# A change to a kernel

A Trainium2 kernel in Tile for eight cores. Each change is traced through the code before it is run; then its result is given, and at the end why.

## The inputs

From the reference program:

~~~python
D_MODEL = 1024
BATCH = 1
SEQ = 256
DEPTH = 2
HEAD_DIM = 64
BLOCK_Q = 128
A_HEADS = 8
A_KV_HEADS = 2
A_WINDOW = 128
B_HEADS = 8
B_KV_HEADS = 2
CMP_LEN = 32
CMP_STRIDE = 16
CMP_HIDDEN = 256
SLC_BLOCK = 64
SLC_TOPN = 8
B_WINDOW = 256
N_ATT_HEADS = A_HEADS + B_HEADS
A_Q_W = A_HEADS * HEAD_DIM
A_KV_W = A_KV_HEADS * HEAD_DIM
B_Q_W = B_HEADS * HEAD_DIM
B_KV_W = B_KV_HEADS * HEAD_DIM
N_GATES = 3 * B_HEADS
IN_SPLITS = (A_Q_W, A_KV_W, A_KV_W, B_Q_W, B_KV_W, B_KV_W, B_KV_W, B_KV_W, B_KV_W, B_KV_W, N_GATES)
IN_PROJ_W = sum(IN_SPLITS)
ATT_W = N_ATT_HEADS * HEAD_DIM
GMLP_W = D_MODEL
GMLP_GROUPS = 8
GMLP_CHUNK = 128
D_FF = 2816
N_EXPERTS = 8
TOP_K = 2
D_FF_EXPERT = 3584
MOE_BLOCK = 256
DN_ALPHA = (2.0 * DEPTH) ** 0.25
DN_BETA = (8.0 * DEPTH) ** -0.25
LN_EPS = 1e-5
N_EVEN = (DEPTH + 1) // 2
N_ODD = DEPTH // 2
kernel_name = 'hybrid_swa_nsa_gmlp_moe_deepnorm'
~~~

The reference program's inputs, by name, type and shape, before any split over the cores:

~~~text
x: bfloat16 [1, 256, 1024]
att_w_in: bfloat16 [1, 1024, 2072]
att_sinks: bfloat16 [1, 8]
cmp_pe_k: bfloat16 [1, 32, 64]
cmp_wk1: bfloat16 [1, 2048, 256]
cmp_wk2: bfloat16 [1, 256, 64]
cmp_pe_v: bfloat16 [1, 32, 64]
cmp_wv1: bfloat16 [1, 2048, 256]
cmp_wv2: bfloat16 [1, 256, 64]
att_w_o: bfloat16 [1, 1024, 1024]
ffn_w_gate: bfloat16 [1, 1024, 2816]
ffn_w_up: bfloat16 [1, 1024, 2816]
ffn_w_down: bfloat16 [1, 2816, 1024]
gmlp_w_in: bfloat16 [1, 1024, 2048]
gmlp_ln_g: bfloat16 [1, 1024]
gmlp_ln_b: bfloat16 [1, 1024]
gmlp_w_s: bfloat16 [1, 8, 128, 128]
gmlp_b_s: bfloat16 [1, 8, 128]
gmlp_w_out: bfloat16 [1, 1024, 1024]
moe_w_router: bfloat16 [1, 1024, 8]
moe_w_gate: bfloat16 [1, 8, 1024, 3584]
moe_w_up: bfloat16 [1, 8, 1024, 3584]
moe_w_down: bfloat16 [1, 8, 3584, 1024]
ln_g: bfloat16 [2, 2, 1024]
ln_b: bfloat16 [2, 2, 1024]
~~~

## The kernel

This version passes the check below.

~~~python
import numpy as np
from concourse import mybir
import concourse.bass as bass
F32 = mybir.dt.float32
BF16 = mybir.dt.bfloat16
U32 = mybir.dt.uint32
ACT = mybir.ActivationFunctionType
ALU = mybir.AluOpType
AX = mybir.AxisListType
SYNC = mybir.DependencyInfo(mybir.DependencyClass.Sync, mybir.DependencyReason.DATA)
NOSYNC = mybir.DependencyInfo(mybir.DependencyClass.NoSync, mybir.DependencyReason.DATA)
GROUPS = [list(range(8))]
CORES = ("core_a", "core_b", "hbm")
ALPHA = float((2.0 * 2) ** 0.25)
EPS = 1e-5
BIG = 1e30
CAP = 96
def input_shard_spec():
    quarter = ("core_b", "hbm")
    return {
        "cmp_wk1": (None, None, quarter),
        "cmp_wv1": (None, None, quarter),
        "cmp_wk2": (None, quarter, None),
        "cmp_wv2": (None, quarter, None),
        "att_sinks": (None, CORES),
        "ffn_w_gate": (None, None, CORES),
        "ffn_w_up": (None, None, CORES),
        "ffn_w_down": (None, CORES, None),
        "gmlp_ln_g": (None, CORES),
        "gmlp_ln_b": (None, CORES),
        "gmlp_w_s": (None, CORES, None, None),
        "gmlp_b_s": (None, CORES, None),
        "gmlp_w_out": (None, CORES, None),
        "moe_w_gate": (None, CORES, None, None),
        "moe_w_up": (None, CORES, None, None),
        "moe_w_down": (None, CORES, None, None),
    }
def _tables():
    bf = mybir.dt.np(BF16) if hasattr(mybir.dt, "np") else None
    import ml_dtypes
    bf = ml_dtypes.bfloat16
    q = np.arange(128)[:, None]
    k = np.arange(128)[None, :]
    diag = np.where(k <= q, q - k, BIG)
    off_a = np.where(k > q, 128 + q - k, BIG)
    off_b = 128 + q - k
    w = np.arange(16)[None, :]
    cmps = []
    for j in range(2):
        d = (j * 128 + q) - (16 * w + 31)
        cmps.append(np.where((d >= 0) & (w < 15), d, BIG))
    dist = np.concatenate([off_a, diag, off_b, diag] + cmps, axis=1).astype(np.float32)
    ident = np.eye(128, dtype=np.float32)
    upper = (np.arange(128)[:, None] < np.arange(128)[None, :]).astype(np.float32)
    ones = np.ones((128, 128), np.float32)
    avg = np.full((128, 128), 1.0 / 1024, np.float32)
    iota = np.broadcast_to(np.arange(256, dtype=np.float32)[None, :], (128, 256))
    tril_t = (np.arange(128)[:, None] <= np.arange(128)[None, :]).astype(np.float32)
    cb = np.concatenate([ident, upper, ones, avg, iota, tril_t, dist], axis=1).astype(bf)
    n = np.arange(1, 17, dtype=np.float32)
    slopes = (2.0 ** (-8.0 * n / 16)).astype(np.float32)
    per_core = np.zeros((8, 128, 8), np.float32)
    t = np.arange(128)
    for c in range(8):
        per_core[c, :, 0] = -slopes[c]
        per_core[c, :, 1] = -slopes[8 + c]
        per_core[c, :, 2] = c
        per_core[c, :, 3] = (t >= 31)
        per_core[c, :, 4] = 1.0
        per_core[c, :, 5] = EPS
    return cb, per_core
def kernel(tc, ins, outs):
    nc = tc.nc
    out = outs[0]
    TE, VE, SE, GP, SP = nc.tensor, nc.vector, nc.scalar, nc.gpsimd, nc.sync
    cb_np, pc_np = _tables()
    cb_d = nc.inline_tensor(cb_np, name="cb_table")
    pc_d = nc.inline_tensor(pc_np, name="pc_table")
    NCB = cb_np.shape[1]
    pid = nc.partition_id()
    grp = pid // 4
    import contextlib
    stack = contextlib.ExitStack()
    perm = stack.enter_context(tc.tile_pool(name="perm", bufs=1))
    psum = stack.enter_context(tc.tile_pool(name="psum", bufs=1, space=bass.MemoryType.PSUM))
    xch = stack.enter_context(tc.tile_pool(name="xch", bufs=1))
    def T(pool, shape, dt, name, **kw):
        return pool.tile(shape, dt, name=name, tag=kw.pop("tag", name), **kw)
    def bank(name, shape=(128, 512), dt=F32, tag="b1", bufs=7):
        return psum.tile(list(shape), dt, name=name, tag=tag, bufs=bufs)
    cb = T(perm, [128, NCB], BF16, "cb")
    ident = cb[:, 0:128]
    upper = cb[:, 128:256]
    ones = cb[:, 256:384]
    avg = cb[:, 384:512]
    iota = cb[:, 512:768]
    trilT = cb[:, 768:896]
    dist0 = 896
    pc = T(perm, [128, 8], F32, "pc")
    nslA, nslB, pidf = pc[:, 0:1], pc[:, 1:2], pc[:, 2:3]
    epst = pc[:, 5:6]
    wg = T(perm, [128, 8, 3584], BF16, "wg")
    wu0 = T(perm, [128, 8, 2048], BF16, "wu0")
    early = tc.tile_pool(name="early", bufs=1)
    E = early.__enter__()
    fpool = tc.tile_pool(name="fpool", bufs=1, side="right")
    Fp = fpool.__enter__()
    x_sb = T(E, [128, 2, 1024], BF16, "x_sb")
    xin = ins["x"][0].rearrange("(j p) d -> p j d", j=2)
    SE.dma_start(out=cb[:, 0:256], in_=cb_d[:, 0:256])
    for j in range(2):
        SP.dma_start(out=x_sb[:, j], in_=xin[:, j])
    SE.dma_start(out=pc[:], in_=pc_d[bass.ds(pid, 1), :, :].rearrange("o p f -> p (o f)"))
    warm = T(perm, [128, 512], BF16, "warm")
    GP.memset(warm[:], 0.0)
    dmy = T(perm, [128, 2], F32, "dmy")
    SE.activation(dmy[:, 0:1], warm[:, 0:1], ACT.Exp)
    wps = psum.tile([128, 512], F32, name="wps", tag="wps", bufs=1)
    def warmup(n, after=None):
        for i in range(n):
            m = TE.matmul(wps[:], lhsT=warm[:, 0:128], rhs=warm[:], start=True, stop=True)
            if i == 0 and after is not None:
                tc.add_manual_dep(m.ins, after.ins.name, SYNC, reason="spread")
    warmup(10)
    vec = T(E, [66, 128], BF16, "vec")
    pev = T(E, [32, 128], BF16, "pev")
    GP.dma_start(out=pev[0:16], in_=ins["cmp_pe_k"][0].rearrange("(m two) h -> m (two h)", two=2))
    GP.dma_start(out=pev[16:32], in_=ins["cmp_pe_v"][0].rearrange("(m two) h -> m (two h)", two=2))
    sink = T(E, [128, 1], BF16, "sink")
    GP.dma_start(out=sink[:], in_=ins["att_sinks"][0:1, 0:1].to_broadcast([128, 1]))
    cw2 = T(E, [128, 64], BF16, "cw2")
    GP.dma_start(out=cw2[0:64], in_=ins["cmp_wk2"][0])
    GP.dma_start(out=cw2[64:128], in_=ins["cmp_wv2"][0])
    GP.dma_start(out=vec[0:32], in_=ins["ln_g"].rearrange("l i (c f) -> (l i c) f", f=128))
    GP.dma_start(out=vec[32:64], in_=ins["ln_b"].rearrange("l i (c f) -> (l i c) f", f=128))
    GP.dma_start(out=vec[64:65], in_=ins["gmlp_ln_g"][:, :])
    GP.dma_start(out=vec[65:66], in_=ins["gmlp_ln_b"][:, :])
    SE.dma_start(out=cb[:, 256:], in_=cb_d[:, 256:])
    w_in = T(E, [128, 8, 643], BF16, "w_in")
    wsrc = ins["att_w_in"][0].rearrange("(k p) n -> p k n", p=128)
    def wload(dst, src_off, width, dyn):
        SP.dma_start(out=w_in[:, :, dst : dst + width], in_=wsrc[:, :, bass.ds(dyn + src_off, width)])
    cw1 = T(E, [128, 2, 16, 64], BF16, "cw1")
    wload(0, 1408, 64, grp * 64)
    wload(64, 1280, 64, grp * 64)
    wload(128, 0, 64, pid * 64)
    wload(192, 768, 64, pid * 64)
    wload(256, 512, 64, grp * 64)
    wload(320, 1536, 64, grp * 64)
    wload(384, 1792, 64, grp * 64)
    SP.dma_start(out=cw1[:, 0], in_=ins["cmp_wk1"][0].rearrange("(m p) h -> p m h", p=128))
    SP.dma_start(out=cw1[:, 1], in_=ins["cmp_wv1"][0].rearrange("(m p) h -> p m h", p=128))
    wload(448, 640, 64, grp * 64)
    wload(512, 1664, 64, grp * 64)
    wload(576, 1920, 64, grp * 64)
    wload(640, 2048, 3, pid * 3)
    pf_prev = []
    pf_todo = []
    def pf(n, after=None):
        for i in range(min(n, len(pf_todo))):
            dst, src = pf_todo.pop(0)
            d = SP.dma_start(out=dst, in_=src)
            if pf_prev:
                tc.add_manual_dep(d.ins, pf_prev[-1].ins.name, NOSYNC, reason="load order")
            if i == 0 and after is not None:
                tc.add_manual_dep(d.ins, after.ins.name, SYNC, reason="keep the queue clear for the exchange")
            if len(pf_prev) >= 2:
                tc.add_manual_dep(d.ins, pf_prev[-2].ins.name, SYNC, reason="load window")
            pf_prev.append(d)
    mg = ins["moe_w_gate"][0, 0].rearrange("(k p) n -> p k n", p=128)
    mu = ins["moe_w_up"][0, 0].rearrange("(k p) n -> p k n", p=128)
    for f in range(14):
        sl = slice(f * 256, (f + 1) * 256)
        pf_todo.append((wg[:, :, sl], mg[:, :, sl]))
        if f < 8:
            pf_todo.append((wu0[:, :, sl], mu[:, :, sl]))
    wo = T(E, [128, 1024], BF16, "wo")
    fg = T(Fp, [128, 8, 352], BF16, "fg")
    fu = T(Fp, [128, 8, 352], BF16, "fu")
    fd = T(Fp, [128, 3, 1024], BF16, "fd")
    gw = T(Fp, [128, 8, 256], BF16, "gw")
    gwo = T(Fp, [128, 1024], BF16, "gwo")
    gsrc = ins["gmlp_w_in"][0].rearrange("(k p) n -> p k n", p=128)
    pf_todo[0:0] = [
        (wo[0:64], ins["att_w_o"][0, bass.ds(pid * 64, 64)]),
        (wo[64:128], ins["att_w_o"][0, bass.ds(pid * 64 + 512, 64)]),
        (fg[:], ins["ffn_w_gate"][0].rearrange("(k p) n -> p k n", p=128)),
        (fu[:], ins["ffn_w_up"][0].rearrange("(k p) n -> p k n", p=128)),
        (fd[:, 0:2], ins["ffn_w_down"][0, 0:256].rearrange("(k p) n -> p k n", p=128)),
        (fd[0:96, 2], ins["ffn_w_down"][0, 256:352]),
        (gw[:, :, 0:128], gsrc[:, :, bass.ds(pid * 128, 128)]),
        (gw[:, :, 128:256], gsrc[:, :, bass.ds(pid * 128 + 1024, 128)]),
        (gwo[:], ins["gmlp_w_out"][0]),
    ]
    pf(2)
    w_s = T(Fp, [128, 128], BF16, "w_s")
    SP.dma_start(out=w_s[:], in_=ins["gmlp_w_s"][0, 0])
    bs_row = T(Fp, [1, 128], BF16, "bs_row")
    SP.dma_start(out=bs_row[:], in_=ins["gmlp_b_s"][0])
    lb_row = T(Fp, [1, 128], BF16, "lb_row")
    SP.dma_start(out=lb_row[:], in_=ins["gmlp_ln_b"][:, :])
    wr = T(perm, [128, 8, 8], BF16, "wr")
    SP.dma_start(out=wr[:], in_=ins["moe_w_router"][0].rearrange("(k p) n -> p k n", p=128))
    order = tc.manual_schedule(engines={mybir.EngineType.PE, mybir.EngineType.DVE, mybir.EngineType.Activation})
    order.__enter__()
    def mm(o, l, r, start=True, stop=True, **kw):
        return TE.matmul(o, lhsT=l, rhs=r, start=start, stop=stop, **kw)
    xT = T(E, [128, 8, 2, 128], BF16, "xT")
    for j in range(2):
        tp = bank(f"xtp{j}", (128, 8, 128), BF16)
        for c in range(8):
            TE.transpose(tp[:, c], x_sb[:, j, c * 128 : (c + 1) * 128], ident)
        VE.tensor_copy(xT[:, 0:4, j], tp[:, 0:4])
        SE.copy(xT[:, 4:8, j], tp[:, 4:8])
    xTf = xT[:].rearrange("p c j t -> p c (j t)")
    pps = bank("pps", (128, 32), BF16)
    TE.transpose(pps[:], pev[:], ident[0:32, 0:32])
    peT = T(E, [128, 32], F32, "peT")
    VE.tensor_copy(peT[:], pps[:])
    peK, peV = peT[:, 0:16], peT[:, 16:32]
    biasA = T(E, [128, 256], F32, "biasA")
    biasB = T(E, [128, 288], F32, "biasB")
    VE.tensor_scalar(biasA[:], cb[:, dist0 : dist0 + 256], nslA, None, ALU.mult)
    VE.tensor_scalar(biasB[:], cb[:, dist0 + 256 : dist0 + 544], nslB, None, ALU.mult)
    pcv = [bank(f"pcv{h}", (128, 256)) for h in range(2)]
    for k in range(8):
        mm(pcv[0][:], w_in[:, k, 0:128], xTf[:, k], start=k == 0, stop=k == 7)
    for k in range(8):
        mm(pcv[1][0:64], w_in[:, k, 64:128], xTf[:, k], start=k == 0, stop=k == 7)
    for k in range(8):
        mm(pcv[1][64:128], w_in[:, k, 0:64], xTf[:, k], start=k == 0, stop=k == 7)
    pq = bank("pq", (128, 256))
    pk = bank("pk", (128, 256))
    for k in range(8):
        mm(pq[:], w_in[:, k, 128:256], xTf[:, k], start=k == 0, stop=k == 7)
    for k in range(8):
        mm(pk[:], w_in[:, k, 256:384], xTf[:, k], start=k == 0, stop=k == 7)
    qT = T(E, [128, 256], BF16, "qT")
    kT = T(E, [128, 256], BF16, "kT")
    SE.mul(qT[:], pq[:], 0.125)
    SE.copy(kT[:], pk[:])
    winK = T(E, [128, 16, 15], BF16, "winK")
    winV = T(E, [128, 16, 15], BF16, "winV")
    def windows(dst, pe, lo, hi):
        for h in range(2):
            rows = slice(0, 64) if h == 0 else slice(64, 128)
            src = lo if h == 0 else hi
            for half in range(2):
                v = src[:, 16 * half : 16 * half + 240].rearrange("p (w m two) -> p m w two", w=15, two=2)[:, :, :, h]
                VE.tensor_tensor(
                    dst[rows, half * 8 : half * 8 + 8],
                    v,
                    pe[rows, half * 8 : half * 8 + 8].unsqueeze(2).to_broadcast([64, 8, 15]),
                    ALU.add,
                )
    windows(winK, peK, pcv[1][0:64], pcv[0][64:128])
    windows(winV, peV, pcv[0][0:64], pcv[1][64:128])
    sinkf = T(E, [128, 2], F32, "sinkf")
    VE.tensor_scalar(sinkf[:, 0:1], sink[:], -1.0, None, ALU.mult)
    VE.tensor_copy(sinkf[:, 1:2], sink[:])
    negm = T(E, [128, 8], F32, "negm")
    den = T(E, [128, 8], F32, "den")
    sA = T(E, [128, 2, 256], F32, "sA")
    sW = T(E, [128, 2, 256], F32, "sW")
    sS = T(E, [128, 2, 256], F32, "sS")
    sC = T(E, [128, 2, 15], F32, "sC")
    eA = T(E, [128, 2, 256], BF16, "eA")
    eW = T(E, [128, 2, 256], BF16, "eW")
    eS = T(E, [128, 2, 256], BF16, "eS")
    eC = T(E, [128, 2, 15], BF16, "eC")
    rr = T(E, [128, 8], F32, "rr")
    dg = T(E, [128, 8, 128], BF16, "dg")
    esk = T(E, [128, 2], F32, "esk")
    def scores(name, q_rows, kt):
        ps = bank(name, (128, 2, 256))
        rows = slice(q_rows, q_rows + 64)
        mm(ps[:, 0, 128:256], qT[rows, 0:128], kt[rows, 0:128])
        mm(ps[:, 1], qT[rows, 128:256], kt[rows, 0:256])
        return ps
    def soft_max(ps, s, bias, col, init):
        for j in range(2):
            sl = slice(128, 256) if j == 0 else slice(0, 256)
            VE.tensor_tensor_reduce(
                s[:, j, sl], ps[:, j, sl], bias[:, sl], -1.0, init, ALU.add, ALU.min, negm[:, col + j : col + j + 1]
            )
    def soft_exp(s, e, col):
        for j in range(2):
            sl = slice(128, 256) if j == 0 else slice(0, 256)
            SE.activation(
                e[:, j, sl], s[:, j, sl], ACT.Exp, scale=-1.0, bias=negm[:, col + j : col + j + 1],
                accum_out=den[:, col + j : col + j + 1],
            )
    def diags(col, gate=None):
        VE.reciprocal(rr[:, col : col + 2], den[:, col : col + 2])
        if gate is not None:
            VE.tensor_tensor(rr[:, col : col + 2], rr[:, col : col + 2], gate, ALU.mult)
        for i in (col, col + 1):
            VE.tensor_scalar(dg[:, i], ident, rr[:, i : i + 1], None, ALU.mult)
    def ptrans(name, e, col):
        ps = bank(name, (128, 3, 128))
        mm(ps[:, 0], e[:, 0, 128:256], dg[:, col])
        mm(ps[:, 1], e[:, 1, 0:128], dg[:, col + 1])
        mm(ps[:, 2], e[:, 1, 128:256], dg[:, col + 1])
        return ps, T(E, [128, 3, 128], BF16, name + "_sb")
    psA = scores("psA", 0, kT)
    psS = scores("psS", 64, kT)
    hk = bank("hk", (128, 15))
    for b, win in enumerate((winK, winV)):
        for m in range(16):
            mm(hk[64 * b : 64 * b + 64], cw1[:, b, m], win[:, m], start=m == 0, stop=m == 15)
    pkw = bank("pkw", (128, 256))
    for k in range(8):
        mm(pkw[64:128], w_in[:, k, 384:448], xTf[:, k], start=k == 0, stop=k == 7)
    soft_max(psA, sA, biasA, 0, sinkf[:, 0:1])
    hkb = T(E, [128, 15], BF16, "hkb")
    hx = T(E, [128, 3, 15], F32, "hx")
    kwT = T(E, [128, 256], BF16, "kwT")
    soft_exp(sA, eA, 0)
    SE.activation(hx[:, 0], hk[:], ACT.Square)
    VE.tensor_scalar(hx[:, 0], hx[:, 0], 0.044715, 1.0, ALU.mult, ALU.add)
    VE.tensor_tensor(hx[:, 1], hx[:, 0], hk[:], ALU.mult)
    SE.activation(hx[:, 2], hx[:, 1], ACT.Tanh, scale=0.7978845608028654)
    SE.copy(kwT[64:128], pkw[64:128])
    soft_max(psS, sS, biasB, 4, 3e38)
    VE.tensor_scalar(hx[:, 2], hx[:, 2], 0.5, 0.5, ALU.mult, ALU.add)
    VE.tensor_tensor(hkb[:], hx[:, 2], hk[:], ALU.mult)
    soft_exp(sS, eS, 4)
    pc2 = [bank(f"pc2{b}", (128, 15)) for b in range(2)]
    for b in range(2):
        mm(pc2[b][64:128], cw2[64 * b : 64 * b + 64], hkb[64 * b : 64 * b + 64])
    psW = scores("psW", 64, kwT)
    csend = T(E, [128, 2, 15], F32, "csend")
    GP.memset(csend[0:64], 0.0)
    for b in range(2):
        csop = VE.tensor_copy(csend[64:128, b], pc2[b][64:128])
    crecv = T(E, [128, 8, 30], F32, "crecv")
    with tc.collective(replica_groups=GROUPS, shared_outs=[crecv[:]], sems=1) as cc:
        inc = cc.remote_dma_broadcast_einops(
            crecv[:], csend[:].rearrange("p a w -> p (a w)"), remote_sem=cc.sems[0], repeat="R p f -> S p R f"
        )
        cc.wait_inc(cc.sems[0], inc, acquire=[crecv[:]])
    pf(6, csop)
    SE.activation(esk[:], negm[:, 0:2], ACT.Exp, bias=sinkf[:, 1:2], scale=1.0)
    pv = bank("pv", (128, 2, 195))
    for j in range(2):
        for k in range(8):
            mm(pv[:, j], xT[:, k, j], w_in[:, k, 448:643], start=k == 0, stop=k == 7)
    soft_max(psW, sW, biasB, 2, 3e38)
    VE.tensor_tensor(den[:, 0:2], den[:, 0:2], esk[:], ALU.add)
    diags(0)
    ptA, ptA_sb = ptrans("ptA", eA, 0)
    soft_exp(sW, eW, 2)
    vv = T(E, [128, 2, 192], BF16, "vv")
    gt = T(E, [128, 2, 3], F32, "gt")
    SE.activation(gt[:], pv[:, :, 192:195], ACT.Tanh, scale=0.5)
    SE.copy(vv[:], pv[:, :, 0:192])
    VE.tensor_scalar(gt[:], gt[:], 0.5, 0.5, ALU.mult, ALU.add)
    VE.tensor_tensor(gt[:, :, 0], gt[:, :, 0], pc[:, 3:5], ALU.mult)
    diags(4, gt[:, :, 1])
    ptS, ptS_sb = ptrans("ptS", eS, 4)
    SE.copy(ptA_sb[:], ptA[:])
    diags(2, gt[:, :, 2])
    ptW, ptW_sb = ptrans("ptW", eW, 2)
    mine = crecv[64:128, bass.ds(grp * 4, 4), :].rearrange("p r f -> p f r")
    csum = T(E, [128, 30], F32, "csum")
    VE.tensor_reduce(csum[64:128], mine, AX.X, ALU.add)
    kcT = T(E, [128, 30], BF16, "kcT")
    VE.tensor_copy(kcT[64:128], csum[64:128])
    SE.copy(ptS_sb[:], ptS[:])
    psC = bank("psC", (128, 2, 15))
    for j in range(2):
        mm(psC[:, j], qT[64:128, j * 128 : (j + 1) * 128], kcT[64:128, 0:15])
    pvt = bank("pvt", (128, 128), BF16)
    TE.transpose(pvt[0:15, 0:64], kcT[64:128, 15:30], ident[64:128, 64:128])
    pot = bank("pot", (128, 2, 128))
    pot2 = bank("pot2", (128, 2, 128))
    mm(pot[0:64, 0], vv[:, 0, 0:64], ptA_sb[:, 0])
    mm(pot[0:64, 1], vv[:, 0, 0:64], ptA_sb[:, 1], stop=False)
    mm(pot[0:64, 1], vv[:, 1, 0:64], ptA_sb[:, 2], start=False)
    for j in range(2):
        VE.tensor_tensor_reduce(
            sC[:, j], psC[:, j], biasB[:, 256 + 16 * j : 271 + 16 * j], -1.0, 3e38, ALU.add, ALU.min, negm[:, 6 + j : 7 + j]
        )
    for j in range(2):
        SE.activation(
            eC[:, j], sC[:, j], ACT.Exp, scale=-1.0, bias=negm[:, 6 + j : 7 + j], accum_out=den[:, 6 + j : 7 + j]
        )
    VE.tensor_copy(ptW_sb[:], ptW[:])
    vcm = T(E, [15, 64], BF16, "vcm")
    VE.tensor_copy(vcm[:], pvt[0:15, 0:64])
    diags(6, gt[:, :, 0])
    oT = T(E, [128, 2, 128], BF16, "oT")
    SE.copy(oT[0:64], pot[0:64])
    psc = bank("ptC", (128, 2, 128))
    for j in range(2):
        mm(psc[0:15, j], eC[:, j], dg[:, 6 + j])
    ptC = T(E, [15, 2, 128], BF16, "ptC_sb")
    for j in range(2):
        seq = []
        for off, pt in ((64, ptS_sb), (128, ptW_sb)):
            if j == 0:
                seq.append((vv[:, 0, off : off + 64], pt[:, 0]))
            else:
                seq.append((vv[:, 0, off : off + 64], pt[:, 1]))
                seq.append((vv[:, 1, off : off + 64], pt[:, 2]))
        (VE.tensor_copy, SE.copy)[j](ptC[:, j], psc[0:15, j])
        seq.append((vcm[:], ptC[:, j]))
        for n, (l, r) in enumerate(seq):
            mm(pot2[64:128, j], l, r, start=n == 0, stop=n == len(seq) - 1)
    VE.tensor_copy(oT[64:128, 0], pot2[64:128, 0])
    SE.copy(oT[64:128, 1], pot2[64:128, 1])
    warmup(2)
    xres = T(E, [128, 8, 32], F32, "xres")
    VE.tensor_copy(xres[:], xTf[:, :, bass.ds(pid * 32, 32)])
    xres = xres[:].rearrange("p c t -> p (c t)")
    vps = bank("vps", (128, 66), BF16)
    TE.transpose(vps[:], vec[:], ident[0:66, 0:66])
    vecT = T(perm, [128, 66], F32, "vecT")
    def ln_gb(l, i):
        o = (l * 2 + i) * 8
        return vecT[:, o : o + 8], vecT[:, 32 + o : 32 + o + 8]
    glnG = vecT[:, 64:65]
    d3_last = [None]
    def preload(func, after):
        SE.activation(dmy[:, 0:1], after, func, scale=0.0)
    def load_ln(after):
        SE.preload_act_table_set("natural_log_exp_and_others")
    def exchange_rows(emit, name, npf, rh, nwarm=6):
        snd = T(xch, [128, 8, 8, 32], BF16, name + "_s", tag="snd", bufs=1)
        ops = []
        for c in range(8):
            ps = bank(f"{name}{c}", (128, 256))
            emit(c, ps[:])
            cp = SE.copy if c % 2 == 0 else VE.tensor_copy
            op = cp(snd[:, :, c, :], ps[:].rearrange("p (s t) -> p s t", t=32))
            for o in ops[(c + 1) % 2 :: 2]:
                tc.declare_no_dep(op.ins, o.ins.name, reason="chunks of the send tile do not overlap")
            ops.append(op)
        last = ops[-1]
        d = T(xch, [128, 8, 256], BF16, name + "_d", tag="rcv", bufs=2)
        with tc.collective(replica_groups=GROUPS, shared_outs=[d[:]], sems=1) as cc:
            inc = cc.remote_dma_broadcast_einops(
                d[:], snd[:].rearrange("p s c t -> p (s c t)"), remote_sem=cc.sems[0], rearrange="R p (S f) -> S p R f"
            )
            cc.wait_inc(cc.sems[0], inc, acquire=[d[:]])
        ps = res_sum(rh, name)
        warmup(nwarm)
        load_ln(snd[:, 7, 6, 0:1])
        pf(npf, last)
        d3_last[:] = [last]
        return d, ps
    def gather_cols(src, name, npf=0, after=None):
        g = T(xch, [128, 8, 256], BF16, name, tag="rcv", bufs=2)
        with tc.collective(replica_groups=GROUPS, shared_outs=[g[:]], sems=1) as cc:
            inc = cc.remote_dma_broadcast_einops(g[:], src, remote_sem=cc.sems[0], repeat="R p f -> S p R f")
            cc.wait_inc(cc.sems[0], inc, acquire=[g[:]])
        pf(npf, after)
        return g
    def rsqrt_(out, var):
        SE.activation(out, var, ACT.Ln)
        return SE.activation(out, out, ACT.Exp, scale=-0.5)
    def residual(xf, name):
        rh = T(perm, [128, 2, 256], BF16, name + "_rh", tag="ln_rh")
        VE.tensor_scalar(rh[:, 0], xf, ALPHA, None, ALU.mult)
        VE.scalar_tensor_tensor(rh[:, 1], xf, ALPHA, rh[:, 0], ALU.mult, ALU.subtract)
        return rh
    def res_sum(rh, name):
        ps = [bank(f"{name}_sum{h}", (128, 128)) for h in range(2)]
        for h in range(2):
            mm(ps[h][:], ident, rh[:, 0, h * 128 : h * 128 + 128], stop=False)
            mm(ps[h][:], ident, rh[:, 1, h * 128 : h * 128 + 128], start=False, stop=False)
        return ps
    def add_norm(d, ps, l, i, name, pre=None, last=False):
        sq = [T(perm, [128, 128], BF16, f"{name}_sq{h}", tag=f"ln_sq{h}") for h in range(2)]
        zb = [T(perm, [128, 128], BF16, f"{name}_zb{h}", tag=f"ln_zb{h}") for h in range(2)]
        for h in range(2):
            for r in range(8):
                mm(ps[h][:], ident, d[:, r, h * 128 : h * 128 + 128], start=False, stop=r == 7)
        SE.activation(sq[0][:], ps[0][:], ACT.Square)
        VE.tensor_copy(zb[1][:], ps[1][:])
        VE.tensor_copy(zb[0][:], ps[0][:])
        SE.activation(sq[1][:], ps[1][:], ACT.Square)
        st = bank(name + "_st", (128, 64))
        for c in range(8):
            mm(st[:, 0:32], avg, zb[c // 4][:, c % 4 * 32 : c % 4 * 32 + 32], start=c == 0, stop=c == 7)
        for c in range(8):
            mm(st[:, 32:64], avg, sq[c // 4][:, c % 4 * 32 : c % 4 * 32 + 32], start=c == 0, stop=c == 7)
        mean = T(perm, [128, 32], F32, name + "_mean", tag="ln_mean")
        VE.tensor_copy(mean[:], st[:, 0:32])
        m2 = T(perm, [128, 32], F32, name + "_m2", tag="ln_m2")
        VE.tensor_tensor(m2[:], mean[:], mean[:], ALU.mult)
        g, b = ln_gb(l, i)
        var = T(perm, [128, 32], F32, name + "_var", tag="ln_var")
        VE.tensor_tensor(var[:], st[:, 32:64], m2[:], ALU.subtract)
        VE.tensor_scalar(var[:], var[:], 0.0, EPS, ALU.max, ALU.add)
        std = T(perm, [128, 32], F32, name + "_std", tag="ln_std")
        rsqrt_(std[:], var[:])
        zc = T(perm, [128, 8, 32], F32, name + "_zc", tag="ln_zc")
        for h in range(2):
            VE.tensor_tensor(
                zc[:, 4 * h : 4 * h + 4],
                ps[h][:].rearrange("p (c t) -> p c t", t=32),
                mean[:].unsqueeze(1).to_broadcast([128, 4, 32]),
                ALU.subtract,
            )
        if pre is not None:
            preload(pre, std[:, 0:1])
        zg = T(perm, [128, 8, 32], F32, name + "_zg", tag="ln_zg")
        GP.tensor_tensor(zg[:], zc[:], g.unsqueeze(2).to_broadcast([128, 8, 32]), ALU.mult)
        rstd = std
        warmup(4)
        zn = T(perm, [128, 8, 32], F32, name + "_zn", tag="ln_zc")
        VE.tensor_tensor(zn[:], zg[:], rstd[:].unsqueeze(1).to_broadcast([128, 8, 32]), ALU.mult)
        xb = T(perm, [128, 32, 8], BF16, name + "_xb", tag="ln_xb")
        xop = VE.tensor_tensor(xb[:].rearrange("p t c -> p c t"), zn[:], b.unsqueeze(2).to_broadcast([128, 8, 32]), ALU.add)
        if not last:
            warmup(4, xop)
        xf = None
        if not last:
            xf = T(perm, [128, 8, 32], F32, name + "_xf", tag="ln_xf", bufs=2)
            GP.tensor_tensor(xf[:], zn[:], b.unsqueeze(2).to_broadcast([128, 8, 32]), ALU.add)
        return xb, xf, xop
    oTf = oT[:].rearrange("p j t -> p (j t)")
    rh0 = residual(xres, "res0")
    d1, s1 = exchange_rows(lambda c, o: mm(o, wo[:, c * 128 : (c + 1) * 128], oTf), "mix1", 4, rh0, 2)
    wst = bank("wst", (128, 128), BF16)
    TE.transpose(wst[:], w_s[:], ident)
    wsT = T(Fp, [128, 128], BF16, "wsT")
    VE.tensor_tensor(wsT[:], wst[:], trilT, ALU.mult)
    prs = bank("prs", (128, 128))
    mm(prs[0:1], ones[:, 0:1], wsT[:])
    rs_row = T(Fp, [1, 128], BF16, "rs_row")
    rs_lo = T(Fp, [1, 128], BF16, "rs_lo")
    rs_f = T(Fp, [1, 128], F32, "rs_f")
    VE.tensor_copy(rs_f[:], prs[0:1])
    VE.tensor_copy(rs_row[:], rs_f[:])
    VE.tensor_tensor(rs_lo[:], rs_f[:], rs_row[:], ALU.subtract)
    pB = bank("pB", (128, 128))
    mm(pB[:], lb_row[:], rs_row[:], stop=False)
    mm(pB[:], lb_row[:], rs_lo[:], start=False, stop=False)
    mm(pB[:], ones[0:1, :], bs_row[:], start=False)
    gB = T(Fp, [128, 128], F32, "gB")
    VE.tensor_copy(gB[:], pB[:])
    VE.tensor_copy(vecT[:], vps[:])
    x1b, x1f, xo1 = add_norm(d1, s1, 0, 0, "ln1", pre=ACT.Silu)
    xg1 = gather_cols(x1b[:].rearrange("p t c -> p (t c)"), "xg1", 0)
    rh1 = residual(x1f[:].rearrange("p c t -> p (c t)"), "res1")
    early.__exit__(None, None, None)
    dpool = tc.tile_pool(name="dpool", bufs=1, reuse_waits="tile")
    D = dpool.__enter__()
    wd = T(D, [128, 28, 1024], BF16, "wd")
    md = ins["moe_w_down"][0, 0].rearrange("(f p) n -> p f n", p=128)
    for h in range(2):
        for f in range(0, 28, 4):
            sl = (slice(None), slice(f, f + 4), slice(512 * h, 512 * h + 512))
            pf_todo.append((wd[sl], md[sl]))
    pf(9, xo1)
    def cols(g, k, j=None):
        v = g[:].rearrange("p r (t c) -> p (r t) c", c=8)
        return v[:, :, k] if j is None else v[:, j * 128 : (j + 1) * 128, k]
    hT = T(Fp, [128, 3, 256], BF16, "hT")
    for f in range(3):
        n = 128 if f < 2 else 96
        ps = bank(f"ffn{f}", (128, 2, 256))
        for a, w in enumerate((fg, fu)):
            for k in range(8):
                mm(ps[0:n, a], w[:, k, f * 128 : f * 128 + n], cols(xg1, k), start=k == 0, stop=k == 7)
        sg = T(Fp, [128, 256], BF16, f"sg{f}", tag="sg", bufs=2)
        SE.activation(sg[0:n], ps[0:n, 0], ACT.Silu)
        VE.tensor_tensor(hT[0:n, f], ps[0:n, 1], sg[0:n], ALU.mult)
    def emit_ffd(c, o):
        for f in range(3):
            n = 128 if f < 2 else 96
            mm(o, fd[0:n, f, c * 128 : (c + 1) * 128], hT[0:n, f], start=f == 0, stop=f == 2)
    d2, s2 = exchange_rows(emit_ffd, "ffn", 3, rh1)
    x2b, x2f, xo2 = add_norm(d2, s2, 0, 1, "ln2", pre=ACT.Gelu_apprx_tanh)
    xg2 = gather_cols(x2b[:].rearrange("p t c -> p (t c)"), "xg2", 2, xo2)
    rh2 = residual(x2f[:].rearrange("p c t -> p (c t)"), "res2")
    pgv = bank("pgv", (128, 2, 128))
    for j in range(2):
        for k in range(8):
            mm(pgv[:, j], cols(xg2, k, j), gw[:, k, 128:256], start=k == 0, stop=k == 7)
    pgu = bank("pgu", (128, 256))
    for k in range(8):
        mm(pgu[:], gw[:, k, 0:128], cols(xg2, k), start=k == 0, stop=k == 7)
    gv = T(Fp, [128, 2, 128], F32, "gv")
    vst = T(Fp, [128, 4], F32, "vst")
    gsq = T(Fp, [128, 2, 128], F32, "gsq")
    for j in range(2):
        SE.activation(gv[:, j], pgv[:, j], ACT.Gelu_apprx_tanh, accum_out=vst[:, j : j + 1])
        gop = VE.tensor_tensor_reduce(gsq[:, j], gv[:, j], gv[:, j], 1.0 / 1024, 0.0, ALU.mult, ALU.add, vst[:, 2 + j : 3 + j])
    gu = T(Fp, [128, 2, 128], F32, "gu")
    guop = SE.activation(gu[:].rearrange("p j t -> p (j t)"), pgu[:], ACT.Gelu_apprx_tanh)
    load_ln(gu[:, 1, 0:1])
    vall = T(Fp, [128, 8, 4], F32, "vall")
    with tc.collective(replica_groups=GROUPS, shared_outs=[vall[:]], sems=1) as cc:
        inc = cc.remote_dma_broadcast_einops(vall[:], vst[:], remote_sem=cc.sems[0], repeat="R p f -> S p R f")
        cc.wait_inc(cc.sems[0], inc, acquire=[vall[:]])
    pf(4, guop)
    vs4 = T(Fp, [128, 4], F32, "vs4")
    VE.tensor_reduce(vs4[:], vall[:].rearrange("p r f -> p f r"), AX.X, ALU.add)
    gvar = T(Fp, [128, 2], F32, "gvar")
    gmean = T(Fp, [128, 2], F32, "gmean")
    VE.scalar_tensor_tensor(gvar[:], vs4[:, 0:2], 1.0 / 1024**2, vs4[:, 0:2], ALU.mult, ALU.mult)
    VE.tensor_scalar(gmean[:], vs4[:, 0:2], 1.0 / 1024, None, ALU.mult)
    VE.tensor_tensor(gvar[:], vs4[:, 2:4], gvar[:], ALU.subtract)
    gvop = VE.tensor_scalar(gvar[:], gvar[:], 0.0, EPS, ALU.max, ALU.add)
    warmup(4)
    warmup(3, gvop)
    grs = T(Fp, [128, 2], F32, "grs")
    rsqrt_(grs[:], gvar[:])
    vh = T(Fp, [128, 2, 128], BF16, "vh")
    pm = bank("pm", (128, 2, 128))
    for j in range(2):
        VE.tensor_scalar(vh[:, j], gv[:, j], gmean[:, j : j + 1], grs[:, j : j + 1], ALU.subtract, ALU.mult)
        mm(pm[:, j], vh[:, j], wsT[:])
    zT = T(Fp, [128, 2, 128], BF16, "zT")
    mx = T(Fp, [128, 2, 128], F32, "mx")
    for j in range(2):
        VE.scalar_tensor_tensor(mx[:, j], pm[:, j], glnG, gB[:], ALU.mult, ALU.add)
        VE.tensor_tensor(zT[:, j], mx[:, j], gu[:, j], ALU.mult)
    zTf = zT[:].rearrange("p j t -> p (j t)")
    d3, s3 = exchange_rows(lambda c, o: mm(o, gwo[:, c * 128 : (c + 1) * 128], zTf), "mix2", 0, rh2)
    fpool.__exit__(None, None, None)
    mpool = tc.tile_pool(name="mpool", bufs=1, side="right", reuse_waits="tile")
    M = mpool.__enter__()
    wu1 = T(M, [128, 8, 1536], BF16, "wu1")
    for f in range(8, 14):
        pf_todo.insert(f - 8, (wu1[:, :, (f - 8) * 256 : (f - 7) * 256], mu[:, :, f * 256 : (f + 1) * 256]))
    pf(3, d3_last[0])
    def wu_(k, f):
        return wu0[:, k, f * 128 : (f + 1) * 128] if f < 16 else wu1[:, k, (f - 16) * 128 : (f - 15) * 128]
    x3b, x3f, xo3 = add_norm(d3, s3, 1, 0, "ln3", pre=ACT.Silu)
    xg3 = gather_cols(x3b[:].rearrange("p t c -> p (t c)"), "xg3")
    rh3 = residual(x3f[:].rearrange("p c t -> p (c t)"), "res3")
    pf(100, xo3)
    plg = bank("plg", (128, 2, 8))
    for j in range(2):
        for c in range(8):
            mm(plg[:, j], cols(xg3, c, j), wr[:, c], start=c == 0, stop=c == 7)
    lg = T(M, [128, 2, 8], F32, "lg")
    VE.tensor_copy(lg[:], plg[:])
    x3t = T(xch, [128, 2, 1024], BF16, "x3t", tag="snd", bufs=1)
    top = T(M, [128, 2, 8], F32, "top")
    tix = T(M, [128, 2, 8], U32, "tix")
    for j in range(2):
        VE.max(top[:, j], lg[:, j])
    for j in range(2):
        VE.max_index(tix[:, j], top[:, j], lg[:, j])
    for j in range(2):
        tp = bank(f"x3tp{j}", (128, 1024), BF16)
        for c in range(8):
            TE.transpose(tp[:, c * 128 : (c + 1) * 128], cols(xg3, c, j), ident)
        x3ps = tp
        if j == 0:
            SE.copy(x3t[:, 0], tp[:])
    hot = T(M, [128, 2, 2], F32, "hot")
    VE.tensor_scalar(hot[:], tix[:, :, 0:2], pidf, None, ALU.is_equal)
    selb = T(M, [128, 2], BF16, "selb")
    VE.tensor_tensor(selb[:], hot[:, :, 0], hot[:, :, 1], ALU.add)
    ppos = bank("ppos", (128, 4))
    mm(ppos[:, 0:1], upper, selb[:, 0:1])
    mm(ppos[:, 1:2], upper, selb[:, 1:2], stop=False)
    mm(ppos[:, 1:2], ones, selb[:, 0:1], start=False)
    sel = T(M, [128, 2], F32, "sel")
    VE.tensor_tensor(sel[:], hot[:, :, 0], hot[:, :, 1], ALU.add)
    VE.tensor_copy(x3t[:, 1], x3ps[:])
    gg = T(M, [128, 2, 2], F32, "gg")
    pos = T(M, [128, 2], F32, "pos")
    VE.tensor_copy(pos[:], ppos[:, 0:2])
    P = T(M, [128, 2, CAP], BF16, "P")
    PG = T(M, [128, 2, CAP], BF16, "PG")
    for j in range(2):
        VE.tensor_scalar(P[:, j], iota[:, 0:CAP], pos[:, j : j + 1], sel[:, j : j + 1], ALU.is_equal, ALU.mult)
    xgT = T(M, [128, 8, CAP], BF16, "xgT")
    for h in range(2):
        pgt = bank(f"pgt{h}", (128, 4, 128))
        for c in range(4):
            for j in range(2):
                cc_ = h * 4 + c
                mm(pgt[:, c, 0:CAP], x3t[:, j, cc_ * 128 : (cc_ + 1) * 128], P[:, j], start=j == 0, stop=j == 1)
        (VE.tensor_copy if h == 0 else SE.copy)(xgT[:, h * 4 : h * 4 + 4], pgt[:, :, 0:CAP])
    dlt = T(M, [128, 2], F32, "dlt")
    VE.tensor_tensor(dlt[:], top[:, :, 1], top[:, :, 0], ALU.subtract)
    SE.activation(dlt[:], dlt[:], ACT.Tanh, scale=0.5)
    VE.tensor_scalar(gg[:, :, 0], dlt[:], -0.5, 0.5, ALU.mult, ALU.add)
    VE.tensor_scalar(gg[:, :, 1], dlt[:], 0.5, 0.5, ALU.mult, ALU.add)
    VE.tensor_tensor(gg[:], gg[:], hot[:], ALU.mult)
    gate = T(M, [128, 2], F32, "gate")
    VE.tensor_tensor(gate[:], gg[:, :, 0], gg[:, :, 1], ALU.add)
    for j in range(2):
        VE.tensor_scalar(PG[:, j], iota[:, 0:CAP], pos[:, j : j + 1], gate[:, j : j + 1], ALU.is_equal, ALU.mult)
    hE = T(M, [128, 28, CAP], BF16, "hE")
    for q in range(7):
        pg_ = bank(f"mg{q}", (128, 4, 128))
        pu_ = bank(f"mu{q}", (128, 4, 128))
        for f4 in range(4):
            f = q * 4 + f4
            for k in range(8):
                mm(pg_[:, f4, 0:CAP], wg[:, k, f * 128 : (f + 1) * 128], xgT[:, k], start=k == 0, stop=k == 7)
            for k in range(8):
                mm(pu_[:, f4, 0:CAP], wu_(k, f), xgT[:, k], start=k == 0, stop=k == 7)
        sgE = T(M, [128, 4, CAP], BF16, f"sgE{q}", tag="sgE", bufs=2)
        SE.activation(sgE[:], pg_[:, :, 0:CAP], ACT.Silu)
        VE.tensor_tensor(hE[:, q * 4 : q * 4 + 4], pu_[:, :, 0:CAP], sgE[:], ALU.mult)
    pst = bank("pst", (128, 2, 128), BF16)
    for j in range(2):
        TE.transpose(pst[0:CAP, j], PG[:, j], ident)
    Sg = T(M, [CAP, 2, 128], BF16, "Sg")
    VE.tensor_copy(Sg[:], pst[0:CAP])
    Sgf = Sg[:].rearrange("p j t -> p (j t)")
    yT = T(M, [128, 8, CAP], BF16, "yT")
    yR = T(M, [CAP, 1024], BF16, "yR")
    def down(c):
        py = bank(f"py{c}", (128, 128))
        for f in range(28):
            mm(py[:, 0:CAP], wd[:, f, c * 128 : (c + 1) * 128], hE[:, f], start=f == 0, stop=f == 27)
        (VE.tensor_copy if c % 2 else SE.copy)(yT[:, c], py[:, 0:CAP])
    def flip(lo, hi):
        pyt = bank(f"pyt{lo}", (128, 512), BF16)
        for c in range(lo, hi):
            TE.transpose(pyt[0:CAP, (c - lo) * 128 : (c - lo + 1) * 128], yT[:, c], ident)
        n = (hi - lo) * 64
        VE.tensor_copy(yR[:, lo * 128 : lo * 128 + n], pyt[0:CAP, 0:n])
        SE.copy(yR[:, lo * 128 + n : hi * 128], pyt[0:CAP, n : 2 * n])
    def emit_moe(c, o):
        if c == 0:
            for k in range(4):
                down(k)
            flip(0, 2)
            down(4)
            down(5)
            flip(2, 4)
            down(6)
            flip(4, 6)
        if c == 4:
            down(7)
            flip(6, 8)
        mm(o, yR[:, c * 128 : (c + 1) * 128], Sgf)
    d4, s4 = exchange_rows(emit_moe, "moe", 0, rh3)
    x4b, _, _ = add_norm(d4, s4, 1, 1, "ln4", last=True)
    pot4 = bank("pot4", (128, 256), BF16)
    for c in range(8):
        q, h = c // 2, c % 2
        TE.transpose(pot4[q * 32 : (q + 1) * 32, h * 128 : (h + 1) * 128], x4b[:, :, c], ident)
    orow = T(M, [128, 256], BF16, "orow")
    VE.tensor_copy(orow[:], pot4[:])
    oall = gather_cols(orow[:], "oall")
    orr = out[0].rearrange("(r t) (q f) -> q t r f", t=32, q=4)
    for q in range(4):
        (SP, SE)[q % 2].dma_start(out=orr[q], in_=oall[q * 32 : (q + 1) * 32])
    order.__exit__(None, None, None)
    mpool.__exit__(None, None, None)
    dpool.__exit__(None, None, None)
    stack.close()
~~~

## The check

Each version is built for the chip and then run in the instruction-level simulator with its race detector on. The run must end, and the outputs must be finite and agree with the reference within bounds. A version can fail by a data race, a semaphore race, a deadlock, NaN or inf, wrong values, a read of memory that it has not written, or a refusal by the build. The simulator fills memory that was never written with NaN and refuses most reads of bytes that still belong to an earlier tile. Tile gives a tile its slot at its first write; tiles of one tag take their slots in the order in which the code first writes them, while other ready work may be reordered; a deadlock over slots is found when the kernel is built.

## Change 1, to the kernel above

~~~diff
--- before.py
+++ after.py
@@ -4,6 +4,7 @@
 F32 = mybir.dt.float32
 BF16 = mybir.dt.bfloat16
 U32 = mybir.dt.uint32
+I32 = mybir.dt.int32
 ACT = mybir.ActivationFunctionType
 ALU = mybir.AluOpType
 AX = mybir.AxisListType
@@ -14,7 +15,7 @@
 ALPHA = float((2.0 * 2) ** 0.25)
 EPS = 1e-5
 BIG = 1e30
-CAP = 96
+SLOTS = 256
 def input_shard_spec():
     quarter = ("core_b", "hbm")
     return {
@@ -634,6 +635,10 @@
     xg3 = gather_cols(x3b[:].rearrange("p t c -> p (t c)"), "xg3")
     rh3 = residual(x3f[:].rearrange("p c t -> p (c t)"), "res3")
     pf(100, xo3)
+    sgE = [T(M, [128, 2, SLOTS], BF16, f"sgE{i}") for i in range(2)]
+    upE = [T(M, [128, 2, SLOTS], BF16, f"upE{i}") for i in range(2)]
+    for t_ in sgE + upE:
+        GP.memset(t_[:], 0.0)
     plg = bank("plg", (128, 2, 8))
     for j in range(2):
         for c in range(8):
@@ -662,24 +667,51 @@
     mm(ppos[:, 0:1], upper, selb[:, 0:1])
     mm(ppos[:, 1:2], upper, selb[:, 1:2], stop=False)
     mm(ppos[:, 1:2], ones, selb[:, 0:1], start=False)
+    mm(ppos[:, 2:3], ones, selb[:, 0:1], stop=False)
+    mm(ppos[:, 2:3], ones, selb[:, 1:2], start=False)
+    cnt = T(M, [1, 2], I32, "cnt")
+    VE.tensor_scalar(cnt[:, 0:1], ppos[0:1, 2:3], 1.0, None, ALU.max)
+    VE.tensor_scalar(cnt[:, 1:2], ppos[0:1, 2:3], 128.5, 255.0, ALU.is_gt, ALU.mult)
+    n_pe = TE.value_load(cnt[:, 0:1], min_val=1, max_val=SLOTS)
+    n_act = SE.value_load(cnt[:, 0:1], min_val=1, max_val=SLOTS)
+    n_dve = VE.value_load(cnt[:, 0:1], min_val=1, max_val=SLOTS)
+    w_pe = TE.value_load(cnt[:, 1:2], min_val=0, max_val=255)
+    shp, shw = TE.shape_register(0), TE.shape_register(1)
+    TE.move_shape([shp, shw], [[(1, n_pe)], [(1, w_pe + 1)]])
+    sha, shv = SE.shape_register(0), VE.shape_register(0)
+    SE.move_shape([sha], [[(1, n_act), (256, 2)]])
+    VE.move_shape([shv], [[(1, n_dve), (256, 2)]])
+    sha1, shv1 = SE.shape_register(1), VE.shape_register(1)
+    SE.move_shape([sha1], [[(1, n_act)]])
+    VE.move_shape([shv1], [[(1, n_dve)]])
+    def mmn(o, l, r, start=True, stop=True):
+        return TE.matmul(o.shape_from_register(shp), lhsT=l, rhs=r.shape_from_register(shp), start=start, stop=stop)
+    def copyn(eng, o, i):
+        if eng is SE:
+            return SE.activation(o.shape_from_register(sha), i.shape_from_register(sha), ACT.Copy)
+        return VE.tensor_copy(o.shape_from_register(shv), i.shape_from_register(shv))
+    def copyn1(eng, o, i):
+        if eng is SE:
+            return SE.activation(o.shape_from_register(sha1), i.shape_from_register(sha1), ACT.Copy)
+        return VE.tensor_copy(o.shape_from_register(shv1), i.shape_from_register(shv1))
     sel = T(M, [128, 2], F32, "sel")
     VE.tensor_tensor(sel[:], hot[:, :, 0], hot[:, :, 1], ALU.add)
     VE.tensor_copy(x3t[:, 1], x3ps[:])
     gg = T(M, [128, 2, 2], F32, "gg")
     pos = T(M, [128, 2], F32, "pos")
     VE.tensor_copy(pos[:], ppos[:, 0:2])
-    P = T(M, [128, 2, CAP], BF16, "P")
-    PG = T(M, [128, 2, CAP], BF16, "PG")
-    for j in range(2):
-        VE.tensor_scalar(P[:, j], iota[:, 0:CAP], pos[:, j : j + 1], sel[:, j : j + 1], ALU.is_equal, ALU.mult)
-    xgT = T(M, [128, 8, CAP], BF16, "xgT")
-    for h in range(2):
-        pgt = bank(f"pgt{h}", (128, 4, 128))
-        for c in range(4):
+    P = T(M, [128, 2, SLOTS], BF16, "P")
+    PG = T(M, [128, 2, SLOTS], BF16, "PG")
+    for j in range(2):
+        VE.tensor_scalar(P[:, j], iota, pos[:, j : j + 1], sel[:, j : j + 1], ALU.is_equal, ALU.mult)
+    xgT = T(M, [128, 8, SLOTS], BF16, "xgT")
+    for h in range(4):
+        pgt = bank(f"pgt{h}", (128, 2, 256))
+        for c in range(2):
             for j in range(2):
-                cc_ = h * 4 + c
-                mm(pgt[:, c, 0:CAP], x3t[:, j, cc_ * 128 : (cc_ + 1) * 128], P[:, j], start=j == 0, stop=j == 1)
-        (VE.tensor_copy if h == 0 else SE.copy)(xgT[:, h * 4 : h * 4 + 4], pgt[:, :, 0:CAP])
+                cc_ = h * 2 + c
+                mmn(pgt[:, c], x3t[:, j, cc_ * 128 : (cc_ + 1) * 128], P[:, j], start=j == 0, stop=j == 1)
+        copyn(VE if h % 2 == 0 else SE, xgT[:, h * 2 : h * 2 + 2], pgt[:])
     dlt = T(M, [128, 2], F32, "dlt")
     VE.tensor_tensor(dlt[:], top[:, :, 1], top[:, :, 0], ALU.subtract)
     SE.activation(dlt[:], dlt[:], ACT.Tanh, scale=0.5)
@@ -689,40 +721,44 @@
     gate = T(M, [128, 2], F32, "gate")
     VE.tensor_tensor(gate[:], gg[:, :, 0], gg[:, :, 1], ALU.add)
     for j in range(2):
-        VE.tensor_scalar(PG[:, j], iota[:, 0:CAP], pos[:, j : j + 1], gate[:, j : j + 1], ALU.is_equal, ALU.mult)
-    hE = T(M, [128, 28, CAP], BF16, "hE")
-    for q in range(7):
-        pg_ = bank(f"mg{q}", (128, 4, 128))
-        pu_ = bank(f"mu{q}", (128, 4, 128))
-        for f4 in range(4):
-            f = q * 4 + f4
+        VE.tensor_scalar(PG[:, j], iota, pos[:, j : j + 1], gate[:, j : j + 1], ALU.is_equal, ALU.mult)
+    def hE(f):
+        return wg[:, f % 2, f // 2 * 256 : f // 2 * 256 + 256]
+    for q in range(14):
+        pg_ = bank(f"mg{q}", (128, 2, 256))
+        pu_ = bank(f"mu{q}", (128, 2, 256))
+        for f2 in range(2):
+            f = q * 2 + f2
             for k in range(8):
-                mm(pg_[:, f4, 0:CAP], wg[:, k, f * 128 : (f + 1) * 128], xgT[:, k], start=k == 0, stop=k == 7)
+                mmn(pg_[:, f2], wg[:, k, f * 128 : (f + 1) * 128], xgT[:, k], start=k == 0, stop=k == 7)
             for k in range(8):
-                mm(pu_[:, f4, 0:CAP], wu_(k, f), xgT[:, k], start=k == 0, stop=k == 7)
-        sgE = T(M, [128, 4, CAP], BF16, f"sgE{q}", tag="sgE", bufs=2)
-        SE.activation(sgE[:], pg_[:, :, 0:CAP], ACT.Silu)
-        VE.tensor_tensor(hE[:, q * 4 : q * 4 + 4], pu_[:, :, 0:CAP], sgE[:], ALU.mult)
-    pst = bank("pst", (128, 2, 128), BF16)
-    for j in range(2):
-        TE.transpose(pst[0:CAP, j], PG[:, j], ident)
-    Sg = T(M, [CAP, 2, 128], BF16, "Sg")
-    VE.tensor_copy(Sg[:], pst[0:CAP])
-    Sgf = Sg[:].rearrange("p j t -> p (j t)")
-    yT = T(M, [128, 8, CAP], BF16, "yT")
-    yR = T(M, [CAP, 1024], BF16, "yR")
+                mmn(pu_[:, f2], wu_(k, f), xgT[:, k], start=k == 0, stop=k == 7)
+        sg_, up_ = sgE[q % 2], upE[q % 2]
+        SE.activation(sg_[:].shape_from_register(sha), pg_[:].shape_from_register(sha), ACT.Silu)
+        copyn(VE, up_[:], pu_[:])
+        VE.tensor_tensor(wg[:, 0:2, q * 256 : (q + 1) * 256], up_[:], sg_[:], ALU.mult)
+    yT = wg[:, 2, 0:2048].rearrange("p (c n) -> p c n", n=256)
+    yR = [wg[:, 3 + h, 0:1024] for h in range(2)]
+    GP.memset(yT, 0.0)
+    GP.memset(yR[1], 0.0)
+    Sg = [T(M, [128, 256], BF16, f"Sg{h}") for h in range(2)]
+    for h in range(2):
+        pst = bank(f"pst{h}", (128, 2, 128), BF16)
+        for j in range(2):
+            TE.transpose(pst[:, j], PG[:, j, h * 128 : (h + 1) * 128], ident)
+        VE.tensor_copy(Sg[h][:], pst[:].rearrange("p j t -> p (j t)"))
     def down(c):
-        py = bank(f"py{c}", (128, 128))
+        py = bank(f"py{c}", (128, 256))
         for f in range(28):
-            mm(py[:, 0:CAP], wd[:, f, c * 128 : (c + 1) * 128], hE[:, f], start=f == 0, stop=f == 27)
-        (VE.tensor_copy if c % 2 else SE.copy)(yT[:, c], py[:, 0:CAP])
+            mmn(py[:], wd[:, f, c * 128 : (c + 1) * 128], hE(f), start=f == 0, stop=f == 27)
+        copyn1(VE if c % 2 else SE, yT[:, c], py[:])
     def flip(lo, hi):
-        pyt = bank(f"pyt{lo}", (128, 512), BF16)
-        for c in range(lo, hi):
-            TE.transpose(pyt[0:CAP, (c - lo) * 128 : (c - lo + 1) * 128], yT[:, c], ident)
-        n = (hi - lo) * 64
-        VE.tensor_copy(yR[:, lo * 128 : lo * 128 + n], pyt[0:CAP, 0:n])
-        SE.copy(yR[:, lo * 128 + n : hi * 128], pyt[0:CAP, n : 2 * n])
+        for h in range(2):
+            pyt = bank(f"pyt{lo}_{h}", (128, 256), BF16)
+            for c in range(lo, hi):
+                TE.transpose(pyt[:, (c - lo) * 128 : (c - lo + 1) * 128], yT[:, c, h * 128 : (h + 1) * 128], ident)
+            n = (hi - lo) * 128
+            (VE.tensor_copy, SE.copy)[h](yR[h][:, lo * 128 : hi * 128], pyt[:, 0:n])
     def emit_moe(c, o):
         if c == 0:
             for k in range(4):
@@ -733,10 +769,16 @@
             flip(2, 4)
             down(6)
             flip(4, 6)
-        if c == 4:
+        if c == 5:
             down(7)
-            flip(6, 8)
-        mm(o, yR[:, c * 128 : (c + 1) * 128], Sgf)
+            flip(6, 7)
+        if c == 7:
+            flip(7, 8)
+        mm(o, yR[0][:, c * 128 : (c + 1) * 128], Sg[0][:], stop=False)
+        TE.matmul(
+            o.shape_from_register(shw), lhsT=yR[1][:, c * 128 : (c + 1) * 128],
+            rhs=Sg[1][:].shape_from_register(shw), start=False, stop=True,
+        )
     d4, s4 = exchange_rows(emit_moe, "moe", 0, rh3)
     x4b, _, _ = add_norm(d4, s4, 1, 1, "ln4", last=True)
     pot4 = bank("pot4", (128, 256), BF16)
~~~

### Trace

1. The diff, hunk by hunk.
 - `I32` is added; `CAP = 96` becomes `SLOTS = 256`.
 - After `pf(100, xo3)`, four M tiles `sgE0/1`, `upE0/1` of [128, 2, 256] are cleared on GpSimd.
 - `ppos` column 2 receives a count. `cnt` (I32) is loaded into PE, ACT and DVE registers, then into shape registers.
 - `P`, `PG`, `xgT` widen to 256; `pgt` becomes four banks.
 - The expert loop runs 14 trips with two banks each. `hE`, `yT`, `yR` now live inside `wg`.
 - `Sg` is split in two; `flip` writes 128-slot halves.
 - `emit_moe` moves `down(7)` and the last flips to c = 5 and c = 7, and each output is a sum of two matmuls.

2. Names. Every printed use of `CAP` after the check (P, PG, xgT, pgt, hE, pg_, pu_, sgE, pst, Sg, yT, yR, py, pyt) is replaced, and `iota` is 256 columns wide. No stale name remains.

3. Space. Removed M bytes per partition: P and PG 768, xgT 1536, hE 5376, sgE 1536, Sg 512, yT 1536, yR 2048, together 13312. Added: sgE and upE 4096, P and PG 2048, xgT 4096, Sg 1024, cnt 8, together 11272. M shrinks. Every new PSUM tile, (128, 2, 256) in F32, is exactly one 2 KiB bank.

4. Is the count sound? Columns 0 and 1 of `ppos` are closed groups before `mm(ppos[:, 2:3], ones, selb[:, 0:1], stop=False)` starts. The Trainium skill's PSUM page says a first matmul clears bits of the bank, not data, so columns 0 and 1 survive. Column 2 then receives both halves in consecutive matmuls with no other start between. The sum is at most 256, exact in F32. `ALU.max` with 1.0 gives 1..256; `is_gt 128.5` times 255 gives 0 or 255. Both are whole numbers for the I32 output in SBUF. VectorE reads one PSUM input, which is legal.

5. Could the register loads deadlock? PE, ACT and DVE follow code order. PE issues `ppos`, then `TE.value_load`, which needs `cnt`. DVE writes `cnt` after `ppos` and after `selb`, which precedes the PE work. ACT has already issued `SE.copy(x3t[:, 0], tp[:])` and then waits. DVE's `x3t[:, 1]` copy comes after its own load, and PE needs it only at `pgt`. No cycle forms.

6. Shape patterns. `sha` and `shv` hold [(1, n), (256, 2)]. Operands: `pgt[:]`, `pg_[:]`, `pu_[:]`, `sg_[:]`, `up_[:]` and `xgT[:, h*2 : h*2+2]` all have middle step 256 and count 2. `shp` is [(1, n)] for `pgt[:, c]`, `P[:, j]`, `xgT[:, k]`, `py[:]`, `hE(f)`, each one free dimension of step 1. `yT[:, c]` uses the one-dimensional `sha1`/`shv1`. All match.

7. Are columns from n onward ever read unwritten? With n = 60: `pgt` is written and copied in 0..59, and `xgT` is read in 0..59 only. `pg_` and `pu_` are read in 0..59. The multiply reads all of `up_[:]` and `sg_[:]`, including 60..255; the GpSimd memsets filled those, and n never changes, so they stay zero. `py` is read in 0..59. The transposes read all of `yT`, whose tail comes from `GP.memset(yT, 0.0)`. `yR[0]` has no memset, but each flip writes 128 partitions of its columns. Every tail has a writer.

8. Reuse of `wg`. Trip q = 0 writes `wg[:, 0:2, 0:256]`. Gate weights for f = 0, 1 sit in those columns and their matmuls feed `pg_`, which the Silu reads before the multiply. Trip q = 1 reads columns 256..511, untouched. Trip 7 writes 1792..2047; trip 8 reads from 2048. Trip 13 writes 3328..3583 after its own use. `hE(f)` for f = 2q + f2 is row f2, columns q·256: the same place the multiply wrote. Could a gate weight be lost? No, the write always trails the read by data flow.

9. `yT` is `wg[:, 2, 0:2048]`, `yR` rows 3 and 4; hE is rows 0 and 1, so they are disjoint. The memsets run on GpSimd, outside the manual order. Could they start while gate matmuls of q ≤ 7 still read row 2? They are issued after those reads on the same tile, so Tile records the write-after-read, and the `yT` copies record a write-after-write. GpSimd writes only SBUF here, which is legal.

10. Early memsets of `sgE`/`upE` may land on former `fpool` bytes. `mpool` opens with `reuse_waits="tile"` after `fpool` exits, and the users of those tiles precede. Across trips, q + 2 rewrites `sg_` only after the q multiply, by tracked dependency.

11. `emit_moe`. c = 0: downs 0..6 and flips (0,2), (2,4), (4,6) provide yR columns 0..767, enough for c = 0..5. c = 5: `down(7)` precedes `flip(6, 7)`, giving 768..895 for c = 6. c = 7: `flip(7, 8)` gives 896..1023. In `flip(7, 8)`, n = 128, and the transpose fills 128 columns of `pyt`. Two pyt banks per flip, each copied at once; seven slots are enough. Each `moe{c}` bank is first written after the banks of the flips in its own `emit_moe` call, in code order.

12. The two-part output. The first matmul writes all 256 columns with start; the second has `start=False` with width w. For n ≤ 128, w = 1: rows of `Sg[1]` and `yR[1]` are both finite and yR[1] is zero, so column 0 gains 0. For n > 128, w = 256 adds the second half. Does missing `stop` on columns 1..255 matter? The Trainium skill's PSUM page states last_mm has no observable effect on hardware, so on the chip those columns hold the finished sum.

13. Values. `Sg[h]` is PG's slots h·128.. transposed to [slot, token], matching yR[h]'s slot partitions. An empty expert uses n = 1 with zero column of P. The extra bf16 rounding in `up_` is small. Capacity is no longer cut at 96.

14. Forecast: no step produced a fault. The riskiest access is the full-width read of `up_`/`sg_` and of `yT` behind register-shaped writes, closed by `GP.memset(t_[:], 0.0)` and `GP.memset(yT, 0.0)`. What is left is whether the builder accepts the register shapes on three engines, which the printed lines do not contradict. The version is expected to pass.

Verdict before the run: it passes the check (chance of passing: 77 in 100).

### Result

The version passed the check.

## Why change 1 passed

A near version read memory that it had not written, or went out of bounds:

~~~text
concourse.bass_interp.WorkerFailure: Worker process crashed during simulation: 1 (exit code 1), 2 (exit code 1), 3 (exit code 1), 4 (exit code 1), 5 (exit code 1), 6 (exit code 1), 7 (exit code 1), 8 (exit code 1)
Worker 1 raised RuntimeError: Attempt to read data for psum tensor mg0_1237 (id: 76) accessed memory that's potentially conflicting with
- x3tp0_1099 (line 91, id: 69)
(The other workers' errors are in this exception's `raised`, and on stderr.)
~~~

From that version to this one:

~~~diff
--- before.py
+++ after.py
@@ -636,4 +636,8 @@
     rh3 = residual(x3f[:].rearrange("p c t -> p (c t)"), "res3")
     pf(100, xo3)
+    sgE = [T(M, [128, 2, SLOTS], BF16, f"sgE{i}") for i in range(2)]
+    upE = [T(M, [128, 2, SLOTS], BF16, f"upE{i}") for i in range(2)]
+    for t_ in sgE + upE:
+        GP.memset(t_[:], 0.0)
     plg = bank("plg", (128, 2, 8))
     for j in range(2):
@@ -730,7 +734,8 @@
             for k in range(8):
                 mmn(pu_[:, f2], wu_(k, f), xgT[:, k], start=k == 0, stop=k == 7)
-        sgE = T(M, [128, 2, SLOTS], BF16, f"sgE{q}", tag="sgE", bufs=2)
-        SE.activation(sgE[:], pg_[:], ACT.Silu)
-        VE.tensor_tensor(wg[:, 0:2, q * 256 : (q + 1) * 256], pu_[:], sgE[:], ALU.mult)
+        sg_, up_ = sgE[q % 2], upE[q % 2]
+        SE.activation(sg_[:].shape_from_register(sha), pg_[:].shape_from_register(sha), ACT.Silu)
+        copyn(VE, up_[:], pu_[:])
+        VE.tensor_tensor(wg[:, 0:2, q * 256 : (q + 1) * 256], up_[:], sg_[:], ALU.mult)
     yT = wg[:, 2, 0:2048].rearrange("p (c n) -> p c n", n=256)
     yR = [wg[:, 3 + h, 0:1024] for h in range(2)]
~~~

The fragile place is the expert loop. `mmn` writes only the first n columns of `pg_[:, f2]` and `pu_[:, f2]`, with n held in a register, while each bank is 256 columns wide per half.

The near version read both whole: `SE.activation(sgE[:], pg_[:], ACT.Silu)`, then `pu_[:]` in the multiply. Columns n to 255 still held an earlier tile. The message names it: a read of `mg0` conflicts with `x3tp0`. Counting first writes on the seven-slot tag (`x3tp0`, `x3tp1`, `ppos`, `pgt0` to `pgt3`) makes `mg0` the eighth, consistent with it taking that bank. The run stopped at `mg0`; the matching read of `mu0` is not run.

Here `pg_[:].shape_from_register(sha)` and `copyn(VE, up_[:], pu_[:])` read the same n columns in each half as were written, n coming from the same `cnt[:, 0:1]` on all three engines. The multiply still runs at full width, but on SBUF tiles whose tails `GP.memset(t_[:], 0.0)` filled once and nothing later writes, n being fixed.

The deciding rule comes from the check and the message: the simulator refuses most reads of bytes that still belong to an earlier tile. The earlier kernel kept write and read equal through the static `0:CAP`.

On a chip. No chip run of this version is shown, and a pass in the simulator leaves that open.

The trace in hindsight. The forecast was right, and for the right reason. Step 7 decided it: it matched the n columns written to `pg_` and `pu_` with the n columns read, and tied the full-width multiply to the memsets. Step 14 named that full-width SBUF read as the riskiest, together with the read of `yT`; the access that failed in the near version is the PSUM read of `pg_`, which only step 7 covers.

Step 3 is false where it says "Every new PSUM tile, (128, 2, 256) in F32, is exactly one 2 KiB bank": `py` is (128, 256) in F32, 1024 bytes, and `pst` and `pyt` are BF16 at 512 bytes. Its byte sums, 13312 and 11272, recount correctly.

The run settles step 14's open doubt: the build accepts these register shapes on PE, ACT and DVE.

To carry over. When a matmul's width moves into a register and nothing else writes the rest of its PSUM tile, check that every read of that tile is bounded by the same count, and that any full-width read of a downstream SBUF tile has its tail filled beforehand.
